# One transformer block with four mixing branches, feed-forward and gated embedding

A Trainium2 kernel in Tile, and a series of changes to it. Each change is traced through the code, then its result is given.

The kernel runs one block over 512 tokens and 1024 channels: attention, gated linear attention, a 31-tap convolution and a spatial gate, each merged through a sigmoid gate, then a feed-forward part, a gated embedding and a final norm. Matrices are split into a high and a low F32R part, so that one product is three TensorE matmuls accumulated in a PSUM bank. `step` issues the matmuls of one or more weight pieces and their evacuation, while generators in `side` are advanced at the start and in the middle of a step and the convolution taps in `filler` are drawn out by a running cost of VectorE against TensorE. SBUF tiles share slots by tag (`u`, `x`, `h`, `v`, `ga`, `gb`), and a tile takes its slot at its first write after an earlier tile has been released. The framework derives the waits from the order in which the code accesses the tiles.

## The inputs

The reference program's inputs, by name, type and shape:

~~~text
x: float32 [1, 512, 1024]
p: float32 [1, 1, 512, 256]
norm1_g: float32 [1, 1024]
w_in: float32 [1, 1024, 5136]
sg_ln_g: float32 [1, 512]
sg_ln_b: float32 [1, 512]
sg_w: float32 [1, 4, 128, 128]
sg_b: float32 [1, 4, 128]
gla_w_a2: float32 [1, 16, 256]
gla_b_a: float32 [1, 256]
gla_norm_g: float32 [1, 512]
att_rel_bias: float32 [1, 8, 320]
conv_dw_w: float32 [1, 31, 512]
conv_dw_b: float32 [1, 512]
conv_ln_g: float32 [1, 512]
conv_ln_b: float32 [1, 512]
w_branch: float32 [1, 4, 512, 1024]
w_gate: float32 [1, 4, 1024, 1024]
b_gate: float32 [1, 4, 1024]
w_out: float32 [1, 1024, 1024]
norm2_g: float32 [1, 1024]
w_ff1: float32 [1, 1024, 4096]
w_ff2: float32 [1, 4096, 1024]
norm3_g: float32 [1, 1024]
w_ple_gate: float32 [1, 1024, 1024]
b_ple_gate: float32 [1, 1024]
w_ple: float32 [1, 256, 1024]
final_g: float32 [1024]
~~~

## The kernel

This version passes the check below. Parts that the changes do not touch are left out, as marked.

~~~python
from contextlib import ExitStack
import concourse.bass as bass
import concourse.tile as tile
from concourse import mybir
F32 = mybir.dt.float32
F32R = mybir.dt.float32r
I32 = mybir.dt.int32
AF = mybir.ActivationFunctionType
OP = mybir.AluOpType
PSUM = bass.MemoryType.PSUM
S = 512
D = 1024
BW = 512
EPS = 1e-6
NKD = D // 128
NKB = BW // 128
DFF = 4096
CONV_K = 31
SPLITS = (512, 512, 256, 256, 512, 512, 16, 512, 512, 512, 512, 512)
NAMES = ("sg_u", "sg_v", "g_q", "g_k", "g_v", "g_r", "g_a", "a_q", "a_k", "a_v", "c_a", "c_g")
COL = {}
_o = 0
for _n, _w in zip(NAMES, SPLITS):
    COL[_n] = _o
    _o += _w
VEC = {}
_o = 0
for _n, _w in (("n1", 8), ("n2", 8), ("n3", 8), ("dwb", 4), ("glag", 4), ("clg", 4), ("clb", 4),
               ("bg", 32), ("dww", 4 * CONV_K)):
    VEC[_n] = _o
    _o += _w
NVEC = _o
HALF0 = VEC["glag"]
W_SLOTS = 5
LEAD = 3
RAW = 4
FILL = 0.76
WARM = 4
E_SLOTS = 28
PAD = 8
SUMS = {"Q1": ("11",), "Q2": ("21",), "Q5": ("11", "12"), "Q6": ("11", "12", "22"), "Q7": ("12", "22"),
        "Q3": ("22",), "Q4": ("11", "12", "22", "21")}
ONTO = {"Q5": "Q1", "Q6": "Q5", "Q4": "Q6"}
ORDER = "Q1 F0 Q2 F1 Q5 F2 F3 Q6 F4 F5 Q7 F6 Q3 F7 Q4".split()
ORDER_LAST = "Q1 Q5 Q2 U0 Q6 Q3 Q7 U1 Q4".split()
MAKE = {"Q1": "s1", "Q2": "s2", "Q5": "s3", "F3": "s4", "Q6": "n22", "F5": "next a11", "Q4": "next a12"}
MAKE_LAST = {"Q1": "a12", "Q5": "s2", "Q2": "s4", "U0": "s3", "Q6": "n22"}
USES = {"Q1": "a11", "Q2": "a12", "Q5": "s1", "Q6": "s2", "Q7": "s3", "Q3": "s4", "Q4": "n22"}
GATES = ((1, 0), (1, 1), (0, 0), (0, 1), (3, 0), (3, 1))
GATE_SUMS = {"Q5": ("11", "12"), "Q1": ("11",), "Q6": ("11", "12", "22"), "Q2": ("21",), "Q7": ("12", "22"),
             "Q3": ("22",), "Q4": ("11", "12", "22", "21")}
GATE_ONTO = {"Q6": "Q5", "Q4": "Q6"}
GATE_ORDER = "Q5 B2 Q1 B3 Q6 Q2 Q7 Q3 Q4 B0 B1".split()
def gate_steps():
    out = []
    for i, e in enumerate(GATES + (None,)):
        for p in GATE_ORDER:
            if p in ("B2", "B3"):
                out.append((p, GATES[i - 1]) if i else ("S", int(p[1])))
            elif e is not None:
                out.append((p, e))
    return out
def layout():
    out = []
    loads = []
    at = {}
    def flush():
        for i in range(len(at.setdefault("done", [])), len(out)):
            at["done"].append(i)
            loads.append(((i,), out[i][-1], None))
# ... lines 71 to 81 left out
    def branch(n):
        for m in range(8):
            out.append(("gate", n, m, 1024))
            if m % 2 == 0:
                out.append(("br", n, m // 2, 1024))
# ... lines 87 to 140 left out
PIECES, LOADS = layout()
BY_DMA = {j for j, (srcs, n, onto) in enumerate(LOADS) if PIECES[srcs[0]][0] in ("gate", "br") and PIECES[srcs[0]][1] == 2
          or PIECES[srcs[0]][1:3] == ("w_in", COL["sg_v"])}
GROWN = {e[2] for e in LOADS if e[2] is not None}
def build(tc, x, w, vec, wa2, sgw, rows, rb, pt, out):
    nc = tc.nc
    PE, ACT, DVE, POOL = nc.tensor, nc.scalar, nc.vector, nc.gpsimd
    ctx = ExitStack()
    gpool = ctx.enter_context(tc.tile_pool(name="sb", bufs=1, reuse_waits="tile"))
    ppool = ctx.enter_context(tc.tile_pool(name="ps", bufs=1, space=PSUM))
    ctx.enter_context(tc.manual_schedule())
    early = ExitStack()
    epool = early.enter_context(tc.tile_pool(name="early", bufs=1, reuse_waits="tile"))
    attention = ExitStack()
    apool = attention.enter_context(tc.tile_pool(name="attention", bufs=1, reuse_waits="tile"))
    cnt = [0]
    cost = {"pe": 0.0, "dve": 0.0}
    def name(p):
        cnt[0] += 1
        return f"{p}{cnt[0]}"
    def U(dt=F32):
        return epool.tile([128, 512], dt, tag="u", bufs=E_SLOTS, name=name("u"))
    def X(dt=F32R):
        return gpool.tile([128, 512], dt, tag="x", bufs=16, name=name("x"))
    def H(dt=F32):
        return gpool.tile([128, 512], dt, tag="h", bufs=8, name=name("h"))
    def V():
        return gpool.tile([128, 512], F32, tag="v", bufs=3, name=name("v"))
    def bank():
        return ppool.tile([128, 512], F32, tag="bank", bufs=8, name=name("b"))
    def small(n):
        return gpool.tile([128, n], F32, tag=f"s{n}", bufs=8, name=name("s"))
    def size(ap):
        n = 1
        for d in ap.shape[1:]:
            n *= d
        return n
    def tt(o, a, b, op):
        cost["dve"] += 60 + 1.05 * size(o)
        return DVE.tensor_tensor(o, a, b, op=op)
    def stt(o, a, s, b, op0, op1):
        cost["dve"] += 80 + 1.05 * size(o)
        return DVE.scalar_tensor_tensor(o, a, s, b, op0=op0, op1=op1)
    def ts(o, a, s1, s2, op0, op1=None):
        cost["dve"] += 60 + 0.55 * size(o)
        if op1 is None:
            return DVE.tensor_scalar(o, a, s1, None, op0=op0)
        return DVE.tensor_scalar(o, a, s1, s2, op0=op0, op1=op1)
    def copy(o, a, **k):
        return ACT.activation(o, a, AF.Copy, **k)
    def mm(o, l, r, start, stop, **k):
        n = max(size(r), 256)
        cost["pe"] += n / 2.4 * (1 if r.dtype == F32R else 4) + 13
        PE.matmul(o, l, r, start=start, stop=stop, **k)
    def transpose(o, i):
        cost["pe"] += 110
        PE.transpose(o, i, ident)
    def split(src, slot=None):
        hi, lo = (slot or U)(F32R), (slot or U)(F32R)
        copy(hi, src)
        tt(lo, src, hi.bitcast(F32), OP.subtract)
        return hi, lo
    def splits(srcs):
        his, los = [X() for _ in srcs], [X() for _ in srcs]
        for hi, src in zip(his, srcs):
            copy(hi, src)
        for hi, lo, src in zip(his, los, srcs):
            tt(lo, src, hi.bitcast(F32), OP.subtract)
        return list(zip(his, los))
    def col(n, i):
        return vecs[:, VEC[n] + i:VEC[n] + i + 1]
    ident = gpool.tile([128, 128], F32, name="ident")
    later = gpool.tile([128, 128], F32, name="later")
    jp = gpool.tile([128, 128], I32, name="jp")
    mean = gpool.tile([128, 128], F32, name="mean")
    ind = gpool.tile([128, 2], F32, name="ind")
    ones = gpool.tile([128, 1], F32, name="ones")
    mhalf = gpool.tile([128, 16], F32, name="mhalf")
    vecs = gpool.tile([128, NVEC], F32, name="vecs")
    sq3 = gpool.tile([128, 2, 4], F32, name="sq3")
    gpool.tile([128, PAD], F32, name="pad")
# ... lines 222 to 225 left out
    def load_piece():
# ... lines 227 to 230 left out
        if onto is None:
            if j in GROWN:
                t = late["pool"].tile([128, 1024], F32, tag="grow", bufs=late["grow"], name=name("grow"))
            else:
                t = gpool.tile([128, 1024], F32, tag="raw", bufs=RAW, name=name("raw"))
# ... lines 236 to 246 left out
    def split_piece(between=None):
# ... lines 248 to 250 left out
        hi = gpool.tile([128, 1024], F32R, tag="wh", bufs=W_SLOTS, name=name("wh"))
        lo = gpool.tile([128, 1024], F32R, tag="wl", bufs=W_SLOTS, name=name("wl"))
# ... lines 253 to 266 left out
    def prefetch(last, lead, most=2):
        k = 0
        while state["split"] < len(LOADS) and state["split"] <= last + lead:
            if state["split"] > last and k >= most:
                break
            split_piece()
            k += 1
# ... lines 274 to 287 left out
    def start(g, wait=0, first=False):
        side.insert(0 if first else len(side), [g, wait, "start"])
    def fill():
        while filler and cost["dve"] < FILL * cost["pe"]:
            try:
                next(filler[0])
            except StopIteration:
                filler.pop(0)
    now = [None]
    def middle():
        advance("mid")
        prefetch(*now[0])
    def step(last, mms, evac, own=True, lead=LEAD):
        prefetch(last, 0)
        now[0] = (last, lead)
        advance()
        b = bank() if own else None
        mms(b)
        fill()
        if evac is not None:
            evac(b)
        return b
    def tok_steps(key, pieces, xs, nw, after, counts=None, lead=LEAD):
        bs = [bank() for _ in range(4)]
        k0 = 0
        for i in range(pieces):
            n = counts[i] if counts else 2
            def mms(_, i=i, n=n, k0=k0):
                for k in range(n):
                    if k == n // 2:
                        middle()
                    for tb in range(4):
                        tok_mm(bs[tb][:, :nw], base[key] + i, k, tb, xs[k0 + k], nw, k0 + k == 0, k0 + k == NKD - 1)
            step(base[key] + i, mms, None, own=False, lead=lead)
            k0 += n
        for tb in range(4):
            after(tb, bs[tb])
    def ch_mm(b, j, xs, c0=0, width=128):
        hi, lo = parts[j]
        n = len(xs)
        sl = lambda t, k: t[:, k * width + c0:k * width + c0 + 128]
        seq = []
        for k in range(n - 1):
            seq += [(hi, k, 0), (hi, k, 1)]
        seq += [(lo, k, 0) for k in range(n - 1)]
        seq += [(hi, n - 1, 0), (hi, n - 1, 1), (lo, n - 1, 0)]
        for i, (t, k, q) in enumerate(seq):
            if i == len(seq) // 2:
                middle()
            mm(b, sl(t, k), xs[k][q], i == 0, i == len(seq) - 1)
    def tok_mm(o, j, i, tb, xk, nw, first, last, c0=0, cn=None):
        hi, lo = parts[j]
        c = slice(i * nw + c0, i * nw + c0 + (cn or nw))
        t = slice(tb * 128, tb * 128 + 128)
        mm(o, xk[0][:, t], hi[:, c], first, False)
        mm(o, xk[0][:, t], lo[:, c], False, False)
        mm(o, xk[1][:, t], hi[:, c], False, last)
    def power(ms, n):
        r = small(n)
        POOL.tensor_tensor(r, ms, mhalf[:, :n], op=OP.pow)
        return r
    def token_stats(b, ss, n=4, c0=0):
        for tb in range(4):
            mm(b[:, c0 + tb:c0 + tb + 1], ss[:, tb * 128:tb * 128 + 128], ones, True, True)
    def spread(r, c0=0):
        b = bank()
        for tb in range(4):
            transpose(b[:, tb * 128:tb * 128 + 128], r[:, c0 + tb:c0 + tb + 1].to_broadcast([128, 128]))
        return b
    def row(i):
        t = U()
        nc.sync.dma_start(t, bass.AP(tensor=rows.tensor, offset=rows.offset + i * 512, ap=[[0, 128], [1, 512]]))
        return t
# ... lines 361 to 365 left out
    def load_x():
        t = H()
        nc.sync.dma_start(t, x[len(xs_raw)])
        xs_raw.append(t)
# ... lines 370 to 413 left out
    for k in range(NKD):
        def scaled(k=k):
            hi, lo = U(F32R), U(F32R)
            copy(hi, xs_raw[k], scale=col("n1", k))
            stt(lo, xs_raw[k], col("n1", k), hi.bitcast(F32), OP.mult, OP.subtract)
            xg.append((hi, lo))
# ... lines 420 to 429 left out
        else:
            n_ = U()
            POOL.tensor_tensor(n_, ss, sq, op=OP.add)
            ss = n_
        if k == NKD - 1:
            b = bank()
            token_stats(b, ss)
            ms = small(4)
            ts(ms, b[:, 0:4], 1.0 / D, EPS, OP.mult, OP.add)
            r1 = power(ms, 4)
        for tb in range(4):
            tok_mm(vb[tb], k // 2, k % 2, tb, xg[k], 512, k == 0, k == NKD - 1)
        if k == NKD - 2:
# ... lines 443 to 447 left out
            DVE.memset(later[64:128, 0:64], 0.0)
            ts(vecs[:, HALF0:], vecs[:, HALF0:], 0.5, None, OP.mult)
    av = []
    for tb in range(4):
        av.append([])
        for i in range(2):
            t = U(F32R)
            v = t.rearrange("p (h q d) -> p h q d", h=4, q=2)
            src = vb[tb][:, i * 256:i * 256 + 256].rearrange("p (h d) -> p h d", h=4)
            copy(v[:, :, 0], src, scale=r1[:, tb:tb + 1])
            stt(v[:, :, 1], src, r1[:, tb:tb + 1], v[:, :, 0].bitcast(F32), OP.mult, OP.subtract)
            av[tb].append(t)
    def normalise():
        b = spread(r1)
        r1b = U()
        copy(r1b, b)
        yield
        for k in range(0, NKD, 2):
            ts_ = [U(), U()]
            for i in range(2):
                stt(ts_[i], xs_raw[k + i], col("n1", k + i), r1b, OP.mult, OP.mult)
            xn.extend(splits(ts_))
            yield
    wa2t = U()[0:33, 0:256]
    nc.sync.dma_start(wa2t, wa2)
    pads = []
    gk, gv, gq, gs, yb = [], [], [], [], [None] * 4
    alr = epool.tile([128, 64], F32, name="alr")
    def gla():
        b = bank()
        for tb in range(4):
            transpose(b[0:16, tb * 128:tb * 128 + 128], alr[:, tb * 16:tb * 16 + 16])
        at = U()
        POOL.memset(at[0:32], 0.0)
        copy(at[0:16], b[0:16])
        POOL.memset(at[32:33], 1.0)
        yield
        la = []
        for i in range(2):
            z = bank()
            for q in range(2):
                tb = 2 * i + q
                mm(z[:, q * 256:q * 256 + 256], at[0:33, tb * 128:tb * 128 + 128], wa2t, True, True)
            la.append(z)
        es = []
# ... lines 493 to 498 left out
        for i in range(2):
            ACT.activation(es[i], es[i], AF.Ln, bias=1.0)
            stt(es[i], la[i], 0.0, es[i], OP.min, OP.subtract)
        la = es
        yield 1
        kd = []
        tot = bank()
        for i in range(2):
            b = bank()
            mm(b, later, la[i], True, True)
            e = U()
# ... lines 510 to 575 left out
    def after(tb, b):
        if tb % 2 == 0:
            gk.append(H())
        copy(gk[-1][:, (tb % 2) * 256:(tb % 2) * 256 + 256], b[:, 0:256], scale=r1[:, tb:tb + 1])
        copy(alr[:, tb * 16:tb * 16 + 16], b[:, 256:272], scale=r1[:, tb:tb + 1])
    tok_steps("gka", 3, xg, 272, after, (3, 3, 2))
    start(gla(), 1, True)
    def after(tb, b):
        t = H()
        copy(t, b, scale=r1[:, tb:tb + 1])
        gv.append(t)
# ... lines 587 to 592 left out
    def rel_load(h):
        m = V()
        nc.sync.dma_start(m, bass.AP(tensor=rb.tensor, offset=rb.offset + h * 639, ap=[[1, 128], [1, 512]]))
        rels[h] = m
# ... lines 597 to 599 left out
    def stacked(b, scale):
        t = apool.tile([128, 2, 512], F32R, tag="stack", bufs=6, name=name("stack"))
        for i in range(2):
            copy(t[0:64, i], b[64 * i:64 * i + 64], scale=scale)
        for i in range(2):
            stt(t[64:128, i], b[64 * i:64 * i + 64], scale, t[0:64, i].bitcast(F32), OP.mult, OP.subtract)
        return t
    def swapped(s):
        t = apool.tile([128, 2, 512], F32R, tag="stack", bufs=6, name=name("stack"))
        POOL.dma_start(t[0:64], s[64:128])
        POOL.dma_start(t[64:128], s[0:64])
        return t
    def head(h):
# ... lines 613 to 623 left out
        def rows_of(t, b_):
            i, c = at_q[b_]
            return t[i][:, c:c + 128 * (b_ + 1)]
# ... lines 627 to 650 left out
        for jb in (0, 1, 3, 2):
            i, c = at_k[jb]
            for b_ in range(jb, 4):
                transpose(tp[i][:, c + (b_ - jb) * 128:c + (b_ - jb) * 128 + 128],
                          rows_of(p, b_)[:, jb * 128:jb * 128 + 128])
        th, tl = [], []
        for i, n in ((0, 512), (1, 512), (2, 256)):
            hi, lo = U(F32R), U(F32R)
            copy(hi[:, :n], tp[i][:, :n])
            tt(lo[:, :n], tp[i][:, :n], hi[:, :n].bitcast(F32), OP.subtract)
            th.append(hi)
            tl.append(lo)
        yield
        o = bank()
        for jb in range(4):
            i, c = at_k[jb]
            n = 512 - 128 * jb
            v = av[jb][h // 4][:, (h % 4) * 128:(h % 4) * 128 + 128]
            dst = o[:, 128 * jb:512]
            mm(dst, v, th[i][:, c:c + n], jb == 0, False)
            mm(dst, v, tl[i][:, c:c + n], False, jb == 3)
        other = U()
        copy(other[r0:r0 + 64], o[64 - r0:128 - r0])
# ... lines 674 to 677 left out
        if h % 2:
            yc[hp] = split(y)
    j = base["qk"]
    for hp in range(4):
        def evac_q(b, hp=hp):
            t = stacked(b, 0.125)
            qs[hp] = (t, swapped(t))
        def evac_k(b, hp=hp):
            ks_[hp] = stacked(b, 1.0)
            start(head(2 * hp), 0)
            start(head(2 * hp + 1), 1)
        step(j, lambda b, j=j: ch_mm(b, j, xn), evac_q)
        step(j + 1, lambda b, j=j: ch_mm(b, j + 1, xn), evac_k)
        j += 2
    acc = [None] * 4
    yd = []
    def taps():
        for t in range(CONV_K):
            for m in range(4):
                src = pads[m][:, t:t + 512]
                wc = vecs[:, VEC["dww"] + m * CONV_K + t:VEC["dww"] + m * CONV_K + t + 1]
                if t == 0:
                    acc[m] = U()
                    ts(acc[m], src, wc, col("dwb", m), OP.mult, OP.add)
                else:
                    stt(acc[m], src, wc, acc[m], OP.mult, OP.add)
                yield
        start(conv_norm(), 0)
    def conv_norm():
        s01, s23, s = U(), U(), U()
        tt(s01, acc[0], acc[1], OP.add)
        tt(s23, acc[2], acc[3], OP.add)
        tt(s, s01, s23, OP.add)
        yield 2
        b = bank()
        mm(b, mean, s, True, True)
        for m in range(4):
            tt(acc[m], acc[m], b, OP.subtract)
        sq = []
        for m in range(4):
            q = U()
            ACT.activation(q, acc[m], AF.Square)
            sq.append(q)
        s01, s23, s = U(), U(), U()
# ... lines 722 to 724 left out
        yield 1
        b = bank()
        token_stats(b, s)
        ms = small(4)
        ts(ms, b[:, 0:4], 1.0 / BW, EPS, OP.mult, OP.add)
        r = power(ms, 4)
        yield 1
        b = spread(r)
        rbc = U()
        copy(rbc, b)
        yield
        for m in range(4):
            z, th = U(), U()
            tt(z, acc[m], rbc, OP.mult)
            ts(z, z, col("clg", m), col("clb", m), OP.mult, OP.add)
            ACT.activation(th, z, AF.Tanh)
            y = U()
            stt(y, th, 1.0, z, OP.add, OP.mult)
            yd.append(split(y))
            if m % 2:
                yield
    j = base["conv"]
    for m in range(4):
        hold = {}
        def evac_g(b, hold=hold):
            t = U()
            ACT.activation(t, b, AF.Tanh, scale=0.5)
            hold["t"] = t
        def evac_a(b, hold=hold, m=m):
            t = epool.tile([128, 544], F32, name=f"pad{m}")
            DVE.memset(t[:, 0:CONV_K - 1], 0.0)
            stt(t[:, CONV_K - 1:CONV_K - 1 + 512], hold["t"], 1.0, b, OP.add, OP.mult)
            pads.append(t)
            if m == 3:
                filler.append(taps())
                cost["pe"] = cost["dve"] = 0.0
        step(j, lambda b, j=j: ch_mm(b, j, xn), evac_g)
        step(j + 1, lambda b, j=j: ch_mm(b, j + 1, xn), evac_a)
        j += 2
    for m in range(2):
        def evac(b):
            t = H()
            copy(t, b, scale=0.125)
            gq.append(t)
        j = base["g_q"] + m
        step(j, lambda b, j=j: ch_mm(b, j, xn), evac)
    for m in range(4):
        def evac(b):
            t = U()
            ACT.activation(t, b, AF.Tanh, scale=0.5)
            stt(t, t, 1.0, b, OP.add, OP.mult)
            gs.append(t)
        j = base["g_r"] + m
        step(j, lambda b, j=j: ch_mm(b, j, xn), evac)
    merged = [None] * 8
    def wait_for(ready):
        while side and not ready():
            advance()
            advance("mid")
    def merge(m, th, b, last=False):
        if merged[m] is None:
            merged[m] = U()
            stt(merged[m], th, 1.0, b, OP.add, OP.mult)
        else:
            stt(th, th, 1.0, b, OP.add, OP.mult)
            tt(merged[m], merged[m], th, OP.add)
        if last:
            hi, lo = U(F32R), U(F32R)
            copy(hi, merged[m], scale=0.5)
            stt(lo, merged[m], 0.5, hi.bitcast(F32), OP.mult, OP.subtract)
            merged[m] = (hi, lo)
    def gate_tanh(o, i, n, m):
        ACT.activation(o, i, AF.Tanh, scale=0.5, bias=col("bg", n * 8 + m))
    def branch(n, key, ys):
        j = base[key]
        for m in range(8):
            gj = j + (m // 2) * 3 + (0 if m % 2 == 0 else 2)
            bj = j + (m // 2) * 3 + 1
            gb = step(max(gj, bj), lambda b, gj=gj: ch_mm(b, gj, xn), None)
            def evac(b, m=m, gb=gb):
                th = U()
                gate_tanh(th, gb, n, m)
                merge(m, th, b)
            step(max(gj, bj), lambda b, bj=bj, m=m: ch_mm(b, bj, ys, c0=(m % 2) * 128, width=256), evac)
    wait_for(lambda: yc[3] is not None)
    attention.close()
    mpool = late["pool"] = early.enter_context(tc.tile_pool(name="gates", bufs=1, reuse_waits="tile"))
# ... lines 812 to 814 left out
    def quarter(i, k, q, f):
        return xn[4 * k + f][q][:, 256 * i:256 * i + 256]
    def combine():
        def parts_of(n, src):
            t = mpool.tile([128, 2, 4, 256], F32R, name=n)
            for h in range(2):
                copy(t[:, 0, 2 * h:2 * h + 2], src[h])
                tt(t[:, 1, 2 * h:2 * h + 2], src[h], t[:, 0, 2 * h:2 * h + 2].bitcast(F32), OP.subtract)
                yield
            xsum[n] = [[t[:, q, f] for q in range(2)] for f in range(4)]
        va = [t.rearrange("p (k t) -> p k t", k=2) for t in x4]
        vt = mpool.tile([128, 2, 512], F32, tag="gb", bufs=1, name=name("vb"))
        vb = [vt[:, h].rearrange("p (k t) -> p k t", k=2) for h in range(2)]
        def add(v, f, i, k, op):
            o = v[f // 2][:, f % 2]
            for q in range(2):
                tt(o, o, quarter(i, k, q, f).bitcast(F32), op)
        def difference(v, f, a, b):
            o = v[f // 2][:, f % 2]
            tt(o, quarter(*a, 0, f).bitcast(F32), quarter(*b, 0, f).bitcast(F32), OP.subtract)
            tt(o, o, quarter(*a, 1, f).bitcast(F32), OP.add)
            tt(o, o, quarter(*b, 1, f).bitcast(F32), OP.subtract)
        for f in range(4):
            difference(va, f, (1, 0), (1, 1))
            yield
        yield from parts_of("s1", va)
        for f in range(4):
            add(va, f, 0, 0, OP.subtract)
            yield
        yield from parts_of("s2", va)
        for f in range(4):
            difference(vb, f, (0, 0), (1, 0))
            yield
        yield from parts_of("s3", vb)
        for f in range(4):
            add(va, f, 0, 1, OP.add)
            yield
    def last_sum():
        for f in range(4):
            copy(quarter(1, 0, 0, f), x4[f // 2][:, 256 * (f % 2):256 * (f % 2) + 256])
        yield "mid"
        for f in range(4):
            tt(quarter(1, 0, 1, f), x4[f // 2][:, 256 * (f % 2):256 * (f % 2) + 256],
               quarter(1, 0, 0, f).bitcast(F32), OP.subtract)
        xsum["s4"] = [[quarter(1, 0, q, f) for q in range(2)] for f in range(4)]
    start(combine(), 0)
    branch(2, "br2", yc)
    rowt = [row(i) for i in range(3)]
    sgt = U().rearrange("p (g i) -> p g i", g=4)
    nc.sync.dma_start(sgt, sgw)
    POOL.memset(sgt[64:128, :, 0:64], 0.0)
    vn, su, ya = [], [], []
    def sg_norm(tb, t):
        bs, ag, sh = small(6), small(2), small(1)
        DVE.bn_stats(bs, t)
        DVE.bn_aggr(ag, bs)
        ts(sh, ag[:, 1:2], EPS, None, OP.add)
        r = power(sh, 1)
        yield
        ts(t, t, ag[:, 0:1], r, OP.subtract, OP.mult)
        POOL.tensor_tensor(t, t, rowt[0], op=OP.mult)
        POOL.tensor_tensor(t, t, rowt[1], op=OP.add)
    def sg_mix():
        yield
        for g in range(4):
            b = bank()
            for tb in range(4):
                mm(b[:, tb * 128:tb * 128 + 128], vn[tb][:, g * 128:g * 128 + 128], sgt[:, g, :], True, True)
            t = U()
            tt(t.rearrange("p (n i) -> p n i", n=4), b.rearrange("p (n i) -> p n i", n=4),
               rowt[2][:, None, g * 128:g * 128 + 128].to_broadcast([128, 4, 128]), OP.add)
            tt(t, t, su[g], OP.mult)
            ya.append(split(t))
            if g % 2:
                yield
    def after(tb, b):
        t = U()
        ACT.activation(t, b, AF.Gelu_apprx_tanh)
        vn.append(t)
        start(sg_norm(tb, t), tb)
    tok_steps("sg_v", 4, xn, 512, after)
    def sg_u(m, j):
        def evac(b):
            t = U()
            ACT.activation(t, b, AF.Gelu_apprx_tanh)
            su.append(t)
            if m == 3:
                start(sg_mix(), 0)
                start(last_sum(), 0, True)
        step(j, lambda b: ch_mm(b, j, xn), evac)
    for m in range(2):
# ... lines 906 to 909 left out
    def load_residual():
        for m in range(8):
            t = H()
            nc.sync.dma_start(t, x[m])
            xr.append(t)
            yield
    ys_of = {1: yb, 0: ya, 3: yd}
    done = {1: lambda: yb[3] is not None, 0: lambda: len(ya) == 4, 3: lambda: len(yd) == 4}
    gsum = {"Q1": "a11", "Q2": "a12", "Q5": "s1", "Q6": "s2", "Q7": "s3", "Q3": "s4", "Q4": "a22"}
    gb = {}
    ga, gc = {}, {}
    def gate_product(p, e):
        j = base[p, e]
        n, u = e
        bk = {"Q1": 2, "Q6": 2, "Q7": 2, "Q4": 2, "Q5": 3, "Q3": 3, "Q2": 1}[p]
        fresh = p in ("Q1", "Q2", "Q5")
        def mms(_):
            if fresh:
                gb[bk] = bank()
            b = gb[bk]
            xs = xsum[gsum[p]]
            hi, lo = parts[j]
            seq = [(hi, f, q, m) for f in range(4) for m in range(2) for q in range(2)]
            seq += [(lo, f, 0, m) for f in range(4) for m in range(2)]
            for i, (t, f, q, m) in enumerate(seq):
                if i == len(seq) // 2:
                    middle()
                mm(b[:, 256 * m:256 * m + 256], t[:, 256 * f + 128 * m:256 * f + 128 * m + 128], xs[f][q],
                   fresh and i == 0, i == len(seq) - 1, skip_group_check=True)
        def evac(_):
            b = gb[bk]
            b2 = b.rearrange("p (m t) -> p m t", m=2)
            if p == "Q1":
                ga[e] = mpool.tile([128, 2, 512], F32, tag="ga", bufs=1, name=name("ga"))
                copy(ga[e][:, :, 0:256], b2)
            elif p == "Q6":
                gc[e] = mpool.tile([128, 2, 512], F32, tag="gb", bufs=1, name=name("gb"))
                copy(gc[e][:, :, 0:256], b2)
                copy(gc[e][:, :, 256:512], gb[3].rearrange("p (m t) -> p m t", m=2))
            elif p == "Q2":
                o = ga[e][:, :, 0:256]
                tt(o, o, b2, OP.add)
                for m in range(2):
                    gate_tanh(o[:, m], o[:, m], n, 4 * u + m)
            elif p == "Q7":
                o = gc[e][:, :, 256:512]
                tt(o, o, b2, OP.subtract)
            elif p == "Q3":
                o = gc[e][:, :, 0:256]
                tt(o, b2, o, OP.subtract)
                for m in range(2):
                    gate_tanh(gc[e][:, m], gc[e][:, m], n, 4 * u + 2 + m)
            elif p == "Q4":
                for m in range(2):
                    gate_tanh(ga[e][:, m, 256:512], b2[:, m], n, 4 * u + m)
        step(j, mms, evac, own=False)
    def branch_product(m, e):
        n, u = e
        j = base[f"B{m // 2 * 2}", e]
        if m == 0 and u == 0:
            wait_for(done[n])
        th = (ga, gc)[m // 2][e][:, m % 2]
        step(j, lambda b: ch_mm(b, j, ys_of[n], c0=(m % 2) * 128, width=256),
             lambda b: merge(4 * u + m, th, b, last=n == 3))
    for p, e in gate_steps():
        if p == "S":
            sg_u(e, base[p, e])
        elif p[0] == "B":
            branch_product(int(p[1]), e)
            if p == "B1" and e == (0, 1):
                start(load_residual(), 4)
        else:
            gate_product(p, e)
    hs, hg = [], []
    ssq = {"s": None}
    def add_square(t):
        q = U() if ssq["s"] is not None else V()
        ACT.activation(q, t, AF.Square)
        if ssq["s"] is None:
            ssq["s"] = q
        else:
            tt(ssq["s"], ssq["s"], q, OP.add)
    def scaled_split(t, g):
        hi, lo = X(), X()
        copy(hi, t, scale=g)
        stt(lo, t, g, hi.bitcast(F32), OP.mult, OP.subtract)
        return hi, lo
    for m in range(8):
        def evac(b, m=m):
            h = xr[m]
            tt(h, h, b, OP.add)
            hg.append(scaled_split(h, col("n2", m)))
            hs.append(h)
            add_square(h)
# ... lines 1004 to 1006 left out
    while side:
        advance()
        advance("mid")
    early.close()
    late["grow"] = 3
    lpool = late["pool"] = ctx.enter_context(tc.tile_pool(name="late", bufs=1, reuse_waits="tile"))
    rn = {}
    def norm_stats():
        b = bank()
        token_stats(b, ssq["s"])
        ms = small(4)
# ... lines 1018 to 1028 left out
    def ff_evac(b, g, m):
        held.append((b, g, m))
        if "n2" in rn:
            while held:
                ff_one(*held.pop(0))
    def ff_one(b, g, m):
        if m % 4 == 0:
            act[g, m // 4] = lpool.tile([128, 4, 512], F32, tag="act", bufs=3, name=name("act"))
        a = act[g, m // 4][:, m % 4]
        stt(a, b, 0.0, rn["n2"], OP.max, OP.mult)
        ACT.activation(a, a, AF.Square)
    ht = {}
    def to_tokens():
        for half in range(2):
            for tb in range(4):
                b = bank()
                for k in range(4):
                    transpose(b[:, k * 128:k * 128 + 128], hs[half * 4 + k][:, tb * 128:tb * 128 + 128])
                t = ht[tb, half] = lpool.tile([128, 512], F32, tag="ht", bufs=8, name=name("ht"))
                copy(t, b)
                yield
        hs.clear()
    combos = {}
    def block(g, i, k):
        return act[g, k][:, :, 256 * i:256 * i + 256]
    def make(g, n):
# ... lines 1055 to 1061 left out
        else:
            if n in ("s1", "s3"):
                combos[n] = lpool.tile([128, 4, 256], F32, tag=n, bufs=1, name=name(n))
# ... lines 1065 to 1073 left out
        t = lpool.tile([128, 2, 4, 256], F32R, tag="combo", bufs=4, name=name("combo"))
# ... lines 1075 to 1085 left out
    CHAIN = {"Q1": 1, "Q2": 1, "Q5": 3, "Q3": 3, "Q6": 2, "Q7": 2, "Q4": 2}
    first_q = {}
    def add_to(tb, half, b, op=OP.add):
        tt(ht[tb, half], ht[tb, half], b, op)
    def spread_q1(i, t):
        add_to(i, 1, t, OP.subtract)
        add_to(2 + i, 1, t, OP.subtract)
        add_to(2 + i, 0, t)
    def product(g, n):
# ... lines 1095 to 1097 left out
        def mms(_):
# ... lines 1099 to 1102 left out
            for h in range(2):
# ... lines 1104 to 1106 left out
                for i in range(2):
                    b = chains[c, i]
                    for k in range(2):
# ... lines 1110 to 1113 left out
                        mm(b, s[0], lo[:, cs], False, False, skip_group_check=True)
                        mm(b, s[1], hi[:, cs], False, last, skip_group_check=True)
        def evac(_):
            for i in range(2):
                b = chains[c, i]
                if n == "Q1":
                    if g == 0:
                        first_q[i] = H()
                        copy(first_q[i], b)
                    elif g < 3:
                        tt(first_q[i], first_q[i], b, OP.add)
                    else:
                        spread_q1(i, b)
                elif n == "Q2":
                    add_to(i, 0, b)
                elif n == "Q5":
                    add_to(2 + i, 1, b)
                elif n == "Q6" or n == "Q3":
                    add_to(i, 1, b)
                elif n == "Q7":
                    add_to(2 + i, 1, b)
                else:
                    add_to(2 + i, 0, b, OP.subtract)
        step(j + 1, mms, evac, own=False)
    ptt, rowp = [], []
    def load_last():
        ts_ = []
        for k in range(2):
            t = H()
            nc.sync.dma_start(t, pt[k])
            ts_.append(t)
        yield 2
        for t in ts_:
            ptt.append(split(t, H))
            yield
        for i in range(4):
            t = H()
            nc.sync.dma_start(t, bass.AP(tensor=rows.tensor, offset=rows.offset + (3 + i) * 512,
                                         ap=[[0, 128], [1, 512]]))
            rowp.append(t)
    ups = {}
    def embedding(half):
        j = base[f"U{half}", 3]
        t = lpool.tile([128, 4, 512], F32, tag="act", bufs=3, name=name("act"))
        bs = [bank() for _ in range(4)]
        def mms(_):
            for tb in range(4):
                if tb == 2:
                    middle()
                for k in range(2):
                    tok_mm(bs[tb], j, k, tb, ptt[k], 512, k == 0, k == 1)
                copy(t[:, tb], bs[tb])
                ups[tb, half] = t[:, tb]
        step(j, mms, None, own=False)
    hg3 = [None] * 8
    def to_channels(k):
        b = bank()
        for tb in range(4):
            transpose(b[:, tb * 128:tb * 128 + 128], ht[tb, k // 4][:, (k % 4) * 128:(k % 4) * 128 + 128])
        hg3[k] = scaled_split(b, col("n3", k))
    def squares(half):
        for tb in range(4):
            q = V()
            ACT.activation(q, ht[tb, half], AF.Square, accum_out=sq3[:, half, tb:tb + 1])
# ... lines 1178 to 1209 left out
    def gate_stats():
        ms = small(4)
        tt(ms, sq3[:, 0], sq3[:, 1], OP.add)
        ts(ms, ms, 1.0 / D, EPS, OP.mult, OP.add)
        rn["n3"] = power(ms, 4)
# ... lines 1215 to 1217 left out
    zt = [lpool.tile([128, 4, 512], F32, tag="combo", bufs=4, name=name("z")) for _ in range(2)]
    def gate(tb, half, b, c=slice(0, 512)):
        z = zs[tb, half] = zt[half][:, tb, c]
        stt(z, b[:, c], rn["n3"][:, tb:tb + 1], rowp[half][:, c], OP.mult, OP.add)
        ACT.activation(z, z, AF.Tanh, scale=0.5)
    def embed(tb, half, c=slice(0, 512)):
        z = zs.pop((tb, half))
        stt(z, z, 1.0, ups[tb, half][:, c], OP.add, OP.mult)
        h = ht[tb, half][:, c]
        stt(h, z, 0.5, h, OP.mult, OP.add)
        a = small(1)
        ACT.activation(z, h, AF.Square, accum_out=a)
        return a
    rms = {}
    def add_sum(tb, a, last=False):
        e = small(1)
        ts(e, a, 1.0 / D, sums.get(tb, EPS), OP.mult, OP.add)
        sums[tb] = e
        if last:
            rms[tb] = power(e, 1)
    def send(tb, half, c):
        nc.sync.dma_start(out[0, tb * 128:tb * 128 + 128, half * 512 + c.start:half * 512 + c.stop], ht[tb, half][:, c])
    def gained(tb, half, c=slice(0, 512)):
        tt(ht[tb, half][:, c], ht[tb, half][:, c], rowp[2 + half][:, c], OP.mult)
    def finish(tb, half, c=slice(0, 512), gain=True):
        o = ht[tb, half][:, c]
        if gain:
            stt(o, o, rms[tb], rowp[2 + half][:, c], OP.mult, OP.mult)
        else:
            copy(o, o, scale=rms[tb])
        send(tb, half, c)
    late_k = (4, 5, 6, 7, 0, 1, 2, 3)
    def channels():
        for i in range(0, 4, 2):
            to_channels(i)
            to_channels(i + 1)
            yield
# ... lines 1255 to 1257 left out
        def mms(_, i=i):
            for q in range(2):
                if q:
                    middle()
                for tb in range(4):
                    tok_mm(bs[tb], base["ple0"] + i, q, tb, hg3[late_k[2 * i + q]], 512, i + q == 0, i + q == 4 and q == 1)
# ... lines 1264 to 1267 left out
    def second(tb, b, c0=0, cn=512):
        for k in range(NKD):
            if cn == 512 and k == NKD // 2:
                middle()
            tok_mm(b[:, c0:c0 + cn], base["ple1"] + k // 2, k % 2, tb, hg3[late_k[k]], 512, k == 0, k == NKD - 1, c0, cn)
    for tb in range(3):
        def evac(b, tb=tb):
            if tb == 0:
                sq[0, 0] = embed(0, 0)
                sq[1, 0] = embed(1, 0)
            else:
                add_sum(tb - 1, sq.pop((tb - 1, 0)))
                a = embed(tb - 1, 1)
                sq[tb + 1, 0] = embed(tb + 1, 0)
                add_sum(tb - 1, a, True)
            gate(tb, 1, b)
            if tb:
                finish(tb - 1, 0)
                finish(tb - 1, 1)
# ... lines 1287 to 1308 left out
def kernel(**inputs):
    import numpy as np
    import concourse.bacc as bacc
    from concourse.bass_utils import run_bass_kernel_spmd
    a = {k: np.asarray(v) for k, v in inputs.items()}
    w_in = a["w_in"][0]
    mats = {"w_in": w_in, "w_out": a["w_out"][0], "w_ff1": a["w_ff1"][0], "w_ple": a["w_ple"][0],
            "w_ple_gate": a["w_ple_gate"][0]}
    def parts_first(m):
        return m.reshape(-1, 128, m.shape[1]).transpose(1, 0, 2)
    wp = np.zeros((len(PIECES), 128, 1024), np.float32)
    gka = parts_first(np.concatenate([w_in[:, COL["g_k"]:COL["g_k"] + 256], w_in[:, COL["g_a"]:COL["g_a"] + 16]], 1))
    for j, e in enumerate(PIECES):
        if e[0] == "tok":
            _, m, c, n, ks, _ = e
            t = parts_first(mats[m][:, c:c + n])[:, ks[0]:ks[-1] + 1]
        elif e[0] == "ch":
            _, m, c, _ = e
            t = parts_first(mats[m][:, c:c + 128])
        elif e[0] == "gka":
            t = gka[:, 3 * e[1]:3 * e[1] + 3]
        elif e[0] == "gate":
            t = parts_first(a["w_gate"][0, e[1]][:, e[2] * 128:e[2] * 128 + 128])
        elif e[0] == "gblock":
            t = parts_first(a["w_gate"][0, e[1]][512 * e[3]:512 * e[3] + 512,
                                                512 * e[2] + 256 * e[4]:512 * e[2] + 256 * e[4] + 256])
        elif e[0] == "br":
            t = parts_first(a["w_branch"][0, e[1]][:, e[2] * 256:e[2] * 256 + 256])
        else:
            r0 = e[1] * 1024 + e[2] * 512 + e[4] * 256
            t = parts_first(a["w_ff2"][0][r0:r0 + 256, e[3] * 512:e[3] * 512 + 512])
        t = t.reshape(128, -1)
        wp[j, :, :t.shape[1]] = t
    cols = lambda v: v.reshape(-1, 128).T
    vec = np.concatenate([cols(a["norm1_g"][0]), cols(a["norm2_g"][0]), cols(a["norm3_g"][0]),
                          cols(a["conv_dw_b"][0]), cols(a["gla_norm_g"][0]), cols(a["conv_ln_g"][0]),
                          cols(a["conv_ln_b"][0]), cols(a["b_gate"][0]),
                          a["conv_dw_w"][0].T.reshape(4, 128, CONV_K).transpose(1, 0, 2).reshape(128, -1)], 1)
    wa2 = np.zeros((33, 256), np.float32)
    wa2[:16] = a["gla_w_a2"][0]
    wa2[32] = a["gla_b_a"][0]
    arrays = {
        "x": a["x"][0].T.reshape(8, 128, S),
        "w": wp,
        "vec": vec,
        "wa2": wa2,
        "sgw": a["sg_w"][0].transpose(2, 0, 1),
        "rows": np.concatenate([a["sg_ln_g"][0], a["sg_ln_b"][0], a["sg_b"][0].reshape(-1), a["b_ple_gate"][0],
                                a["final_g"]]).reshape(7, 512),
        "rb": np.pad(a["att_rel_bias"][0], ((0, 0), (64, 255)), mode="edge"),
        "pt": a["p"][0, 0].T.reshape(2, 128, S),
    }
    arrays = {k: np.ascontiguousarray(v) for k, v in arrays.items()}
    nc = bacc.Bacc("TRN2", target_bir_lowering=False, num_devices=1, dynamic_dma_scratch_size=4096)
    args = [nc.dram_tensor(k, v.shape, F32, kind="ExternalInput").ap() for k, v in arrays.items()]
    args.append(nc.dram_tensor("out", (1, S, D), F32, kind="ExternalOutput").ap())
# ... lines 1365 to 1369 left out
~~~

## The check

Each version is built for the chip and then run in the instruction-level simulator with its race detector on. The run must end, and the outputs must be finite and agree with the reference within bounds. A version can fail by a data race (a PSUM bank conflict among them), a semaphore race, a deadlock, NaN or inf, wrong values, a read of memory that it has not written, or a refusal by the build. The simulator fills memory that was never written with NaN and refuses most reads of bytes that still belong to an earlier tile. Tile gives a tile its slot at its first write; tiles of one tag take their slots in the order in which the code first writes them, while other ready work may be reordered; a deadlock over slots is found when the kernel is built.

## Change 1, to the kernel above

~~~diff
--- before.py
+++ after.py
@@ -1148,7 +1148,7 @@
             yield
         for i in range(4):
             t = H()
-            nc.sync.dma_start(t, bass.AP(tensor=rows.tensor, offset=rows.offset + (3 + i) * 512,
+            nc.sync.dma_start(t, bass.AP(tensor=rows.tensor, offset=rows.offset + (2 + i) * 512,
                                          ap=[[0, 128], [1, 512]]))
             rowp.append(t)
     ups = {}
~~~

The change makes `load_last` read its four rows of `rows` starting at row 2 instead of row 3, and leaves the array built in `kernel` as it is. Two things are to be checked: whether `rowp[0]` to `rowp[3]` hold the `b_ple_gate` and `final_g` rows of the seven-row `rows`, and whether `gate`, `gained` and `finish` index `rowp` in agreement with that layout.

`kernel` concatenates `sg_ln_g`, `sg_ln_b` and `sg_b` with 512 values each, then `b_ple_gate` and `final_g` with 1024 each, and reshapes them to seven rows. Rows 0, 1 and 2 are the first three vectors, rows 3 and 4 the gate bias, rows 5 and 6 the final gain. With `(2 + i) * 512` and `i` from 0 to 3 the DMA reads rows 2 to 5. `rowp[0]` is therefore `sg_b`, `rowp[1]` and `rowp[2]` are the two halves of `b_ple_gate`, and `rowp[3]` is the first half of `final_g`.

`gate` adds `rowp[half]`, while `gained` and `finish` multiply by `rowp[2 + half]`, and no index was shifted to match. Channels 0 to 511 are gated with `sg_b` and scaled at the end by the second half of the gate bias. Channels 512 to 1023 are gated with the first half of the bias and scaled by `final_g[0:512]`.

All four reads lie inside the tensor, so nothing refuses them. The whole output is scaled by wrong vectors.

Verdict: it gives wrong values.

Result: the version gave wrong values.

~~~text
output 0 (1, 512, 1024): relative error 3.023e+00 (under 2e-2 is asked for); farthest at (0, 275, 335): 51.332950592041016 for -3.633331060409546
~~~

## Change 2, to the kernel above

This one passes the check and is taken as given; a later change starts from it.

~~~diff
--- before.py
+++ after.py
@@ -25,7 +25,7 @@
     _o += _w
 VEC = {}
 _o = 0
-for _n, _w in (("n1", 8), ("n2", 8), ("n3", 8), ("dwb", 4), ("glag", 4), ("clg", 4), ("clb", 4),
+for _n, _w in (("n1", 8), ("n2", 8), ("n3", 8), ("dwb", 4), ("slg", 4), ("glag", 4), ("clg", 4), ("clb", 4),
                ("bg", 32), ("dww", 4 * CONV_K)):
     VEC[_n] = _o
     _o += _w
@@ -34,10 +34,10 @@
 W_SLOTS = 5
 LEAD = 3
 RAW = 4
-FILL = 0.76
+FILL = 0.85
 WARM = 4
 E_SLOTS = 28
-PAD = 8
+PAD = 16
 SUMS = {"Q1": ("11",), "Q2": ("21",), "Q5": ("11", "12"), "Q6": ("11", "12", "22"), "Q7": ("12", "22"),
         "Q3": ("22",), "Q4": ("11", "12", "22", "21")}
 ONTO = {"Q5": "Q1", "Q6": "Q5", "Q4": "Q6"}
@@ -176,13 +176,13 @@
             n *= d
         return n
     def tt(o, a, b, op):
-        cost["dve"] += 60 + 1.05 * size(o)
+        cost["dve"] += 125 + 1.095 * size(o)
         return DVE.tensor_tensor(o, a, b, op=op)
     def stt(o, a, s, b, op0, op1):
-        cost["dve"] += 80 + 1.05 * size(o)
+        cost["dve"] += (125 if isinstance(s, float) else 190) + 1.095 * size(o)
         return DVE.scalar_tensor_tensor(o, a, s, b, op0=op0, op1=op1)
     def ts(o, a, s1, s2, op0, op1=None):
-        cost["dve"] += 60 + 0.55 * size(o)
+        cost["dve"] += 125 + 0.83 * size(o)
         if op1 is None:
             return DVE.tensor_scalar(o, a, s1, None, op0=op0)
         return DVE.tensor_scalar(o, a, s1, s2, op0=op0, op1=op1)
@@ -733,16 +733,18 @@
         rbc = U()
         copy(rbc, b)
         yield
-        for m in range(4):
-            z, th = U(), U()
-            tt(z, acc[m], rbc, OP.mult)
-            ts(z, z, col("clg", m), col("clb", m), OP.mult, OP.add)
-            ACT.activation(th, z, AF.Tanh)
-            y = U()
-            stt(y, th, 1.0, z, OP.add, OP.mult)
-            yd.append(split(y))
-            if m % 2:
-                yield
+        for pair in ((0, 1), (2, 3)):
+            zs_, ths = [U(), U()], [U(), U()]
+            for z, m in zip(zs_, pair):
+                tt(z, acc[m], rbc, OP.mult)
+                ts(z, z, col("clg", m), col("clb", m), OP.mult, OP.add)
+            for z, th in zip(zs_, ths):
+                ACT.activation(th, z, AF.Tanh)
+            yield "mid"
+            for z, th in zip(zs_, ths):
+                stt(z, th, 1.0, z, OP.add, OP.mult)
+            yd.extend(pair_split(zs_))
+            yield
     j = base["conv"]
     for m in range(4):
         hold = {}
@@ -859,7 +861,7 @@
         xsum["s4"] = [[quarter(1, 0, q, f) for q in range(2)] for f in range(4)]
     start(combine(), 0)
     branch(2, "br2", yc)
-    rowt = [row(i) for i in range(3)]
+    rowt = [row(i) for i in range(2)]
     sgt = U().rearrange("p (g i) -> p g i", g=4)
     nc.sync.dma_start(sgt, sgw)
     POOL.memset(sgt[64:128, :, 0:64], 0.0)
@@ -872,26 +874,41 @@
         r = power(sh, 1)
         yield
         ts(t, t, ag[:, 0:1], r, OP.subtract, OP.mult)
-        POOL.tensor_tensor(t, t, rowt[0], op=OP.mult)
-        POOL.tensor_tensor(t, t, rowt[1], op=OP.add)
+    def sg_bias():
+        yield 1
+        b = bank()
+        for g in range(4):
+            mm(b[:, g * 128:g * 128 + 128], rowt[0][:, g * 128:g * 128 + 128], sgt[:, g, :], True, True)
+        tt(rowt[1], rowt[1], b, OP.add)
+    def pair_split(pair):
+        his, los = [U(F32R) for _ in pair], [U(F32R) for _ in pair]
+        for hi, t in zip(his, pair):
+            copy(hi, t)
+        for hi, lo, t in zip(his, los, pair):
+            tt(lo, t, hi.bitcast(F32), OP.subtract)
+        return list(zip(his, los))
     def sg_mix():
         yield
-        for g in range(4):
-            b = bank()
-            for tb in range(4):
-                mm(b[:, tb * 128:tb * 128 + 128], vn[tb][:, g * 128:g * 128 + 128], sgt[:, g, :], True, True)
-            t = U()
-            tt(t.rearrange("p (n i) -> p n i", n=4), b.rearrange("p (n i) -> p n i", n=4),
-               rowt[2][:, None, g * 128:g * 128 + 128].to_broadcast([128, 4, 128]), OP.add)
-            tt(t, t, su[g], OP.mult)
-            ya.append(split(t))
-            if g % 2:
-                yield
+        for pair in ((0, 1), (2, 3)):
+            mixed = []
+            for g in pair:
+                b = bank()
+                for tb in range(4):
+                    mm(b[:, tb * 128:tb * 128 + 128], vn[tb][:, g * 128:g * 128 + 128], sgt[:, g, :], True, True)
+                t = U()
+                stt(t.rearrange("p (n i) -> p n i", n=4), b.rearrange("p (n i) -> p n i", n=4), col("slg", g),
+                    rowt[1][:, None, g * 128:g * 128 + 128].to_broadcast([128, 4, 128]), OP.mult, OP.add)
+                tt(t, t, su[g], OP.mult)
+                mixed.append(t)
+            yield "mid"
+            ya.extend(pair_split(mixed))
+            yield
     def after(tb, b):
         t = U()
         ACT.activation(t, b, AF.Gelu_apprx_tanh)
         vn.append(t)
         start(sg_norm(tb, t), tb)
+    start(sg_bias(), 0)
     tok_steps("sg_v", 4, xn, 512, after)
     def sg_u(m, j):
         def evac(b):
@@ -1148,7 +1165,7 @@
             yield
         for i in range(4):
             t = H()
-            nc.sync.dma_start(t, bass.AP(tensor=rows.tensor, offset=rows.offset + (3 + i) * 512,
+            nc.sync.dma_start(t, bass.AP(tensor=rows.tensor, offset=rows.offset + (2 + i) * 512,
                                          ap=[[0, 128], [1, 512]]))
             rowp.append(t)
     ups = {}
@@ -1341,7 +1358,7 @@
         wp[j, :, :t.shape[1]] = t
     cols = lambda v: v.reshape(-1, 128).T
     vec = np.concatenate([cols(a["norm1_g"][0]), cols(a["norm2_g"][0]), cols(a["norm3_g"][0]),
-                          cols(a["conv_dw_b"][0]), cols(a["gla_norm_g"][0]), cols(a["conv_ln_g"][0]),
+                          cols(a["conv_dw_b"][0]), cols(a["sg_ln_g"][0]), cols(a["gla_norm_g"][0]), cols(a["conv_ln_g"][0]),
                           cols(a["conv_ln_b"][0]), cols(a["b_gate"][0]),
                           a["conv_dw_w"][0].T.reshape(4, 128, CONV_K).transpose(1, 0, 2).reshape(128, -1)], 1)
     wa2 = np.zeros((33, 256), np.float32)
@@ -1353,8 +1370,8 @@
         "vec": vec,
         "wa2": wa2,
         "sgw": a["sg_w"][0].transpose(2, 0, 1),
-        "rows": np.concatenate([a["sg_ln_g"][0], a["sg_ln_b"][0], a["sg_b"][0].reshape(-1), a["b_ple_gate"][0],
-                                a["final_g"]]).reshape(7, 512),
+        "rows": np.concatenate([a["sg_ln_b"][0], a["sg_b"][0].reshape(-1), a["b_ple_gate"][0],
+                                a["final_g"]]).reshape(6, 512),
         "rb": np.pad(a["att_rel_bias"][0], ((0, 0), (64, 255)), mode="edge"),
         "pt": a["p"][0, 0].T.reshape(2, 128, S),
     }
~~~

## Change 3, on top of change 2

This one passes the check and is taken as given; later changes start from it.

~~~diff
--- before.py
+++ after.py
@@ -36,7 +36,7 @@
 RAW = 4
 FILL = 0.85
 WARM = 4
-E_SLOTS = 28
+E_SLOTS = 26
 PAD = 16
 SUMS = {"Q1": ("11",), "Q2": ("21",), "Q5": ("11", "12"), "Q6": ("11", "12", "22"), "Q7": ("12", "22"),
         "Q3": ("22",), "Q4": ("11", "12", "22", "21")}
@@ -50,13 +50,13 @@
 GATE_SUMS = {"Q5": ("11", "12"), "Q1": ("11",), "Q6": ("11", "12", "22"), "Q2": ("21",), "Q7": ("12", "22"),
              "Q3": ("22",), "Q4": ("11", "12", "22", "21")}
 GATE_ONTO = {"Q6": "Q5", "Q4": "Q6"}
-GATE_ORDER = "Q5 B2 Q1 B3 Q6 Q2 Q7 Q3 Q4 B0 B1".split()
+GATE_ORDER = "Q5 Q1 B0 B1 Q6 Q2 Q3 Q7 B2 B3 Q4".split()
 def gate_steps():
     out = []
     for i, e in enumerate(GATES + (None,)):
         for p in GATE_ORDER:
-            if p in ("B2", "B3"):
-                out.append((p, GATES[i - 1]) if i else ("S", int(p[1])))
+            if p in ("B0", "B1"):
+                out.append((p, GATES[i - 1]) if i else ("S", 2 + int(p[1])))
             elif e is not None:
                 out.append((p, e))
     return out
@@ -689,6 +689,14 @@
         step(j, lambda b, j=j: ch_mm(b, j, xn), evac_q)
         step(j + 1, lambda b, j=j: ch_mm(b, j + 1, xn), evac_k)
         j += 2
+    def pair_split(pair, out):
+        his, los = [U(F32R) for _ in pair], [U(F32R) for _ in pair]
+        for hi, t in zip(his, pair):
+            copy(hi, t)
+        yield
+        for hi, lo, t in zip(his, los, pair):
+            tt(lo, t, hi.bitcast(F32), OP.subtract)
+        out.extend(zip(his, los))
     acc = [None] * 4
     yd = []
     def taps():
@@ -738,13 +746,15 @@
             for z, m in zip(zs_, pair):
                 tt(z, acc[m], rbc, OP.mult)
                 ts(z, z, col("clg", m), col("clb", m), OP.mult, OP.add)
+            yield "mid"
             for z, th in zip(zs_, ths):
                 ACT.activation(th, z, AF.Tanh)
-            yield "mid"
+            yield
             for z, th in zip(zs_, ths):
                 stt(z, th, 1.0, z, OP.add, OP.mult)
-            yd.extend(pair_split(zs_))
-            yield
+            yield "mid"
+            yield from pair_split(zs_, yd)
+            yield "mid"
     j = base["conv"]
     for m in range(4):
         hold = {}
@@ -821,8 +831,10 @@
             t = mpool.tile([128, 2, 4, 256], F32R, name=n)
             for h in range(2):
                 copy(t[:, 0, 2 * h:2 * h + 2], src[h])
+            yield "mid"
+            for h in range(2):
                 tt(t[:, 1, 2 * h:2 * h + 2], src[h], t[:, 0, 2 * h:2 * h + 2].bitcast(F32), OP.subtract)
-                yield
+            yield
             xsum[n] = [[t[:, q, f] for q in range(2)] for f in range(4)]
         va = [t.rearrange("p (k t) -> p k t", k=2) for t in x4]
         vt = mpool.tile([128, 2, 512], F32, tag="gb", bufs=1, name=name("vb"))
@@ -880,13 +892,6 @@
         for g in range(4):
             mm(b[:, g * 128:g * 128 + 128], rowt[0][:, g * 128:g * 128 + 128], sgt[:, g, :], True, True)
         tt(rowt[1], rowt[1], b, OP.add)
-    def pair_split(pair):
-        his, los = [U(F32R) for _ in pair], [U(F32R) for _ in pair]
-        for hi, t in zip(his, pair):
-            copy(hi, t)
-        for hi, lo, t in zip(his, los, pair):
-            tt(lo, t, hi.bitcast(F32), OP.subtract)
-        return list(zip(his, los))
     def sg_mix():
         yield
         for pair in ((0, 1), (2, 3)):
@@ -901,8 +906,7 @@
                 tt(t, t, su[g], OP.mult)
                 mixed.append(t)
             yield "mid"
-            ya.extend(pair_split(mixed))
-            yield
+            yield from pair_split(mixed, ya)
     def after(tb, b):
         t = U()
         ACT.activation(t, b, AF.Gelu_apprx_tanh)
@@ -957,23 +961,24 @@
             b = gb[bk]
             b2 = b.rearrange("p (m t) -> p m t", m=2)
             if p == "Q1":
-                ga[e] = mpool.tile([128, 2, 512], F32, tag="ga", bufs=1, name=name("ga"))
+                ga[e] = mpool.tile([128, 2, 512], F32, tag="ga", bufs=2, name=name("ga"))
                 copy(ga[e][:, :, 0:256], b2)
+            elif p == "Q5":
+                gc[e] = mpool.tile([128, 2, 512], F32, tag="gb", bufs=1, name=name("gb"))
+                copy(gc[e][:, :, 256:512], b2)
             elif p == "Q6":
-                gc[e] = mpool.tile([128, 2, 512], F32, tag="gb", bufs=1, name=name("gb"))
                 copy(gc[e][:, :, 0:256], b2)
-                copy(gc[e][:, :, 256:512], gb[3].rearrange("p (m t) -> p m t", m=2))
             elif p == "Q2":
                 o = ga[e][:, :, 0:256]
                 tt(o, o, b2, OP.add)
                 for m in range(2):
                     gate_tanh(o[:, m], o[:, m], n, 4 * u + m)
+            elif p == "Q3":
+                o = gc[e][:, :, 0:256]
+                tt(o, b2, o, OP.subtract)
             elif p == "Q7":
                 o = gc[e][:, :, 256:512]
                 tt(o, o, b2, OP.subtract)
-            elif p == "Q3":
-                o = gc[e][:, :, 0:256]
-                tt(o, b2, o, OP.subtract)
                 for m in range(2):
                     gate_tanh(gc[e][:, m], gc[e][:, m], n, 4 * u + 2 + m)
             elif p == "Q4":
@@ -983,7 +988,7 @@
     def branch_product(m, e):
         n, u = e
         j = base[f"B{m // 2 * 2}", e]
-        if m == 0 and u == 0:
+        if m == 2 and u == 0:
             wait_for(done[n])
         th = (ga, gc)[m // 2][e][:, m % 2]
         step(j, lambda b: ch_mm(b, j, ys_of[n], c0=(m % 2) * 128, width=256),
@@ -993,7 +998,7 @@
             sg_u(e, base[p, e])
         elif p[0] == "B":
             branch_product(int(p[1]), e)
-            if p == "B1" and e == (0, 1):
+            if p == "B3" and e == (0, 1):
                 start(load_residual(), 4)
         else:
             gate_product(p, e)
~~~

## Change 4, on top of change 3

~~~diff
--- before.py
+++ after.py
@@ -459,7 +459,7 @@
             av[tb].append(t)
     def normalise():
         b = spread(r1)
-        r1b = U()
+        r1b = V()
         copy(r1b, b)
         yield
         for k in range(0, NKD, 2):
@@ -468,7 +468,7 @@
                 stt(ts_[i], xs_raw[k + i], col("n1", k + i), r1b, OP.mult, OP.mult)
             xn.extend(splits(ts_))
             yield
-    wa2t = U()[0:33, 0:256]
+    wa2t = V()[0:33, 0:256]
     nc.sync.dma_start(wa2t, wa2)
     pads = []
     gk, gv, gq, gs, yb = [], [], [], [], [None] * 4
@@ -973,12 +973,12 @@
                 tt(o, o, b2, OP.add)
                 for m in range(2):
                     gate_tanh(o[:, m], o[:, m], n, 4 * u + m)
+            elif p == "Q7":
+                o = gc[e][:, :, 256:512]
+                tt(o, o, b2, OP.subtract)
             elif p == "Q3":
                 o = gc[e][:, :, 0:256]
                 tt(o, b2, o, OP.subtract)
-            elif p == "Q7":
-                o = gc[e][:, :, 256:512]
-                tt(o, o, b2, OP.subtract)
                 for m in range(2):
                     gate_tanh(gc[e][:, m], gc[e][:, m], n, 4 * u + 2 + m)
             elif p == "Q4":
~~~

The change allocates `r1b` and `wa2t` with `V` instead of `U`, and moves the `gate_tanh` calls on `gc[e]` from the `Q7` evacuation to that of `Q3`. Two things are to be checked: whether the three slots of tag `v` serve `r1b`, `wa2t` and the `rel_load` tiles without a deadlock, and whether `gate_tanh` reads `gc[e]` after both its halves are final under `GATE_ORDER`.

`r1b` is written by one `copy` in `normalise` and last read by its eight `stt` calls; `wa2t` is written by one DMA and read by four matmuls in `gla`. None of these readers uses a `rels` tile, so both slots come back without one, and a third slot remains for `rel_load`. What decides lies at the second place.

`GATE_ORDER` is `"Q5 Q1 B0 B1 Q6 Q2 Q3 Q7 B2 B3 Q4"`, so Q3 is evacuated before Q7. By then Q5 has filled columns 256:512 of `gc[e]` and Q6 columns 0:256. Q3 finishes 0:256 and then calls `gate_tanh(gc[e][:, m], gc[e][:, m], n, 4 * u + 2 + m)` in place over all 512 columns. Columns 256:512 still hold the Q5 product alone.

Q7 follows with `tt(o, o, b2, OP.subtract)` on those columns and takes the raw sum in bank 2 off an already squashed value. B2 and B3 pass the result to `merge`, which forms `(th + 1) * b`. Tokens 256 to 511 of these channel blocks get wrong gates for `n` = 1, 0 and 3, the branches in `GATES`.

Verdict: it gives wrong values.

Result: the version gave wrong values.

~~~text
output 0 (1, 512, 1024): relative error 3.468e-01 (under 2e-2 is asked for); farthest at (0, 306, 817): -1.1564464569091797 for 1.416845679283142
~~~

## Change 5, on top of change 3

~~~diff
--- before.py
+++ after.py
@@ -459,7 +459,7 @@
             av[tb].append(t)
     def normalise():
         b = spread(r1)
-        r1b = U()
+        r1b = V()
         copy(r1b, b)
         yield
         for k in range(0, NKD, 2):
@@ -468,7 +468,7 @@
                 stt(ts_[i], xs_raw[k + i], col("n1", k + i), r1b, OP.mult, OP.mult)
             xn.extend(splits(ts_))
             yield
-    wa2t = U()[0:33, 0:256]
+    wa2t = V()[0:33, 0:256]
     nc.sync.dma_start(wa2t, wa2)
     pads = []
     gk, gv, gq, gs, yb = [], [], [], [], [None] * 4
@@ -831,10 +831,8 @@
             t = mpool.tile([128, 2, 4, 256], F32R, name=n)
             for h in range(2):
                 copy(t[:, 0, 2 * h:2 * h + 2], src[h])
-            yield "mid"
-            for h in range(2):
                 tt(t[:, 1, 2 * h:2 * h + 2], src[h], t[:, 0, 2 * h:2 * h + 2].bitcast(F32), OP.subtract)
-            yield
+                yield
             xsum[n] = [[t[:, q, f] for q in range(2)] for f in range(4)]
         va = [t.rearrange("p (k t) -> p k t", k=2) for t in x4]
         vt = mpool.tile([128, 2, 512], F32, tag="gb", bufs=1, name=name("vb"))
@@ -873,7 +871,7 @@
         xsum["s4"] = [[quarter(1, 0, q, f) for q in range(2)] for f in range(4)]
     start(combine(), 0)
     branch(2, "br2", yc)
-    rowt = [row(i) for i in range(2)]
+    rowt = [row(i) for i in range(3)]
     sgt = U().rearrange("p (g i) -> p g i", g=4)
     nc.sync.dma_start(sgt, sgw)
     POOL.memset(sgt[64:128, :, 0:64], 0.0)
~~~

The change allocates `r1b` and `wa2t` with `V`, returns `parts_of` to one copy, subtraction and yield per half, and loads three rows into `rowt` instead of two. Two things are to be checked: whether the 26 slots of tag `u` accommodate the tile `rowt[2]` without a deadlock, and whether `combine` finishes reading `vt` before `Q5` writes the next `gb` tile.

`wa2t` and `r1b`, which stood beside 16 `xg` and 8 `av` tiles in tag `u`, now belong to `v`; no reader of either uses a `rels` tile, so their slots come back without one. `row(2)` adds one tile between `rowt[1]` and `sgt`. Its DMA reads row 2 of six, and no line reads `rowt[2]`, so its release depends on that DMA alone. `sgt` is loaded by the next DMA on the same queue: a slot that could serve `sgt` serves `rowt[2]` first, returns when the data has landed, and then serves `sgt`. No circle arises.

`combine` reaches its last read of `vt` in the 18th resumption: 4 differences, 2 halves of `s1`, 4 additions, 2 halves of `s2`, 4 differences, 2 halves of `s3`. `branch(2, "br2", yc)` has 16 steps and `tok_steps("sg_v", 4, xn, 512, after)` four, each calling `advance()`. Q5 comes after these 20. ScalarE is a strict FIFO, as the Trainium skill's page "PSUM — Partial Sum Buffer" states, and the copies that read `vt` stand ahead of the one that first writes `gc[e]`, and the subtractions that read `vt` need nothing later, so the single `gb` slot passes on. The last addition into `va` falls in the 22nd resumption, and `last_sum`, which reads `x4`, starts at S 3, after at least 24 calls of `advance()`.

Verdict: it passes the check.

Result: the version passed the check.
